# A change to a kernel

A Trainium2 kernel in Tile. Each change is traced through the code before it is run; then its result is given, and at the end why.

## The inputs

From the reference program:

~~~python
D_MODEL = 1024
BATCH = 1
SEQ = 512
DEPTH = 2
GRID_W = 64
CTX_LEN = 256
N_BRANCH = 4
BRANCH_W = D_MODEL // 4
HEAD_DIM = 64
MLA_HEADS = 4
MLA_NOPE = 64
MLA_ROPE = 32
MLA_V = 64
MLA_Q_RANK = 256
MLA_KV_RANK = 128
SWA_Q_HEADS = 4
SWA_KV_HEADS = 2
WINDOW = 128
SWA_BLOCK = 128
AXA_Q_HEADS = 4
AXA_KV_HEADS = 2
LRU_WIDTH = BRANCH_W
LRU_BLOCKS = 4
LRU_BLOCK = LRU_WIDTH // LRU_BLOCKS
LRU_C = 8.0
CONV_W = 4
CONV_LEFT = 2
Q_BLOCK = 128
ROPE_THETA = 10000.0
RMS_EPS = 1e-6
NEG_INF = -1e30
IN_SIZES = (MLA_Q_RANK, MLA_KV_RANK, MLA_ROPE,
            SWA_Q_HEADS * HEAD_DIM, SWA_KV_HEADS * HEAD_DIM, SWA_KV_HEADS * HEAD_DIM,
            AXA_Q_HEADS * HEAD_DIM, AXA_KV_HEADS * HEAD_DIM, AXA_KV_HEADS * HEAD_DIM,
            LRU_WIDTH,
            N_BRANCH * BRANCH_W,
            N_BRANCH * D_MODEL)
IN_COLS = sum(IN_SIZES)
kernel_name = 'hybrid_parallel_mla_swa_axial_rglru_dit'
~~~

The reference program's inputs, by name, type and shape:

~~~text
x: float32 [1, 512, 1024]
c: float32 [1, 1024]
ctx: float32 [1, 256, 1024]
c_ctx: float32 [1024]
w_mod: float32 [2, 1024, 3072]
b_mod: float32 [2, 3072]
norm_w: float32 [2, 1024]
w_in: float32 [2, 1024, 6816]
mla_cq_norm: float32 [2, 256]
mla_ckv_norm: float32 [2, 128]
mla_w_uq: float32 [2, 256, 384]
mla_w_ukv: float32 [2, 128, 512]
mla_q_norm: float32 [2, 96]
mla_k_norm: float32 [2, 96]
swa_q_norm: float32 [2, 64]
swa_k_norm: float32 [2, 64]
swa_sink: float32 [2, 4]
axa_q_norm: float32 [2, 64]
axa_k_norm: float32 [2, 64]
lru_conv_w: float32 [2, 4, 256]
lru_conv_b: float32 [2, 256]
lru_w_r: float32 [2, 2, 4, 64, 64]
lru_b_r: float32 [2, 2, 256]
lru_w_i: float32 [2, 2, 4, 64, 64]
lru_b_i: float32 [2, 2, 256]
lru_lambda: float32 [2, 2, 256]
w_branch: float32 [2, 4, 256, 1024]
w_out: float32 [2, 1024, 1024]
~~~

## The kernel

This version passes the check below. Parts that the changes do not touch are left out, as marked.

~~~python
import numpy as np
import concourse.bass as bass
from concourse import mybir
from concourse.masks import make_identity
F32 = mybir.dt.float32
F32R = mybir.dt.float32r
BF16 = mybir.dt.bfloat16
AF = mybir.ActivationFunctionType
ALU = mybir.AluOpType
AX = mybir.AxisListType
PSUM = bass.MemoryType.PSUM
DRAM = bass.MemoryType.DRAM
DEPTH, D, SEQ, CTX, GRID_W = 2, 1024, 512, 256, 64
TOK = SEQ + CTX
NXT, NT = SEQ // 128, TOK // 128
KT = D // 128
EPS = 1e-6
MLA, SWA, AXA, LRU = 0, 1, 2, 3
# ... lines 19 to 21 left out
RV_MQ, RV_MK, RV_SQ, RV_SK, RV_AQ, RV_AK, RV_SINK, RV_N = 0, 96, 192, 256, 320, 384, 448, 452
TB_CH, TB_SH, TB_CM, TB_SM, TB_N = 0, 256, 512, 640, 768
def slot_names():
    s = []
    for j in range(2):
        s += [('lru', j, h) for h in range(2)]
# ... lines 28 to 34 stand in the diff
        s += [('mrg', f, h) for h in range(2)]
    for b in range(4):
        s += [('br', b, fp) for fp in range(4)]
    for f in range(8):
        s += [('out', f, h) for h in range(2)]
    return {n: i for i, n in enumerate(s)}
SLOT = slot_names()
NS = len(SLOT)
def body(tc, xT, c2, ccol, wmod, wmod0, pvec, rvec, tabs, wall, out):
# ... lines 44 to 47 left out
    with st:
        cst = st.enter_context(tc.tile_pool(name="cst", bufs=1))
        wp = st.enter_context(tc.tile_pool(name="wp", bufs=5))
        sb = st.enter_context(tc.tile_pool(name="sb", bufs=1))
        tp = st.enter_context(tc.tile_pool(name="tp", bufs=2))
        dp = st.enter_context(tc.tile_pool(name="dp", bufs=1, space=DRAM))
        pg = st.enter_context(tc.tile_pool(name="pg", bufs=2, space=PSUM))
        ps = st.enter_context(tc.tile_pool(name="ps", bufs=1, space=PSUM))
# ... lines 56 to 62 stand in the diff
            return sb.tile([128, TOK], F32, name=name, tag="g3", bufs=4)
        def gt3(name):
            return sb.tile([128, TOK], F32, name=name, tag="gt", bufs=3)
        def gps(name):
            return pg.tile([128, 512], F32, name=name, tag="g")
        def tps(name):
            return pt.tile([128, 512], F32, name=name, tag="t")
# ... lines 70 to 96 left out
        with contextlib.nullcontext():
# ... lines 98 to 110 left out
            for n in (15, 13, 11, 9, 7, 5, 3, 1):
                dve.tensor_tensor(out=ab, in0=ab, in1=u, op=ALU.mult)
                dve.tensor_scalar(out=ab, in0=ab, scalar1=1.0 / n, scalar2=None, op0=ALU.add)
            dve.scalar_tensor_tensor(out=ab, in0=ab, scalar=2.0, in1=s, op0=ALU.mult, op1=ALU.mult)
            dve.tensor_tensor(out=ab, in0=ab, in1=r, op=ALU.add)
            dve.tensor_scalar(out=sp2, in0=ab, scalar1=2.0, scalar2=None, op0=ALU.mult)
# ... lines 117 to 134 stand in the diff
            t = cst.tile([128, 16], F32, name="scol")
            th = tp.tile([128, 16], F32, name="scolt", tag="sm5")
            sp.dma_start(out=t, in_=ccol)
            act.activation(out=th, in_=t, func=AF.Tanh, scale=0.5)
            act.activation(out=th, in_=th, func=AF.Identity, scale=0.5, bias=half_b[:, 0:1])
# ... lines 140 to 163 left out
        def scale1(l, f):
            if 8 <= f < 16:
                k = f - 8
                dve.tensor_scalar(out=s1[l][:, k, :], in0=mod[l][:, f, :], scalar1=1.0,
                                  scalar2=pv[:, PV_NORM + 8 * l + k:PV_NORM + 8 * l + k + 1],
                                  op0=ALU.add, op1=ALU.mult)
# ... lines 170 to 176 stand in the diff
                act.activation(out=th, in_=th, func=AF.Identity, scale=0.5, bias=half_b[:, 0:1])
                dve.tensor_tensor(out=t, in0=t, in1=th, op=ALU.mult)
                ts.append(t)
            return ts
        def modvec(l, f, sc, tile_fn, both=True):
            w = tile_fn(f"wm{l}_{f}")
# ... lines 183 to 186 left out
            for i in range(2 if both else 1):
                dst = junk if (both and i == 0) else w
# ... lines 189 to 198 left out
        SEGS = [(0, SEQ), (SEQ, CTX)]
        def sumsq(xk, k, state):
# ... lines 201 to 203 left out
            else:
                sq = p4("sq")
                act.activation(out=sq[:, :TOK], in_=xk, func=AF.Square)
                pool.tensor_tensor(out=state['acc'], in0=state['acc'], in1=sq[:, :TOK], op=ALU.add)
        def rstd_bcast(state):
            acc = state['acc']
# ... lines 210 to 223 left out
            h = sb.tile([128, 2, TOK], F32R, name=f"hx{l}_{k}", tag="hx", bufs=8)
# ... lines 225 to 232 left out
        def fgemm(l, key, hx, segs):
            ws = [wload(l, key + (h,)) for h in range(2)]
            res = []
            for o, n in segs:
                p = gps("fg")
                for k in range(KT):
                    w = ws[k // 4]
                    c = (k % 4) * 128
                    mm3(p[:, :n], (w[0][:, c:c + 128], w[1][:, c:c + 128]),
                        (hx[k][:, 0, o:o + n], hx[k][:, 1, o:o + n]), k == 0, k == KT - 1)
                res.append(p)
            return res
        def tload(l, g, n=256):
            return [wload(l, (g, i), 2 * n) for i in range(4)]
        def tgemm(p, ws, n, hx, t):
# ... lines 248 to 255 stand in the diff
        def head_norm(raw, T, H, Dh, gain, rope):
            G = T * H
            N = G * Dh
            r3 = raw.rearrange("p (g d) -> p g d", g=G)
            sq = tp.tile([128, 512], F32, name="hn_sq", tag="sa", bufs=1)
            act.activation(out=sq[:, :N], in_=raw, func=AF.Square)
            ss = tp.tile([128, 8], F32, name="hn_ss", tag="hss", bufs=3)
# ... lines 263 to 266 left out
            if rope is not None:
# ... lines 268 to 271 left out
                tail = r3[:, :, Dh - R:Dh].rearrange("p (t h) d -> p t h d", t=T)
# ... lines 273 to 275 left out
                sinb = sin.rearrange("p (t d) -> p t d", t=T).unsqueeze(2).to_broadcast([128, T, H, R])
                pool.tensor_tensor(out=v2[:, :, :, :hR], in0=tail[:, :, :, hR:], in1=sinb[:, :, :, :hR], op=ALU.mult)
                pool.tensor_tensor(out=v2[:, :, :, hR:], in0=tail[:, :, :, :hR], in1=sinb[:, :, :, hR:], op=ALU.mult)
                dve.tensor_tensor(out=v1, in0=tail, in1=cosb, op=ALU.mult)
                dve.tensor_tensor(out=tail, in0=v1, in1=v2, op=ALU.add)
        def raw_tile(name):
# ... lines 282 to 300 stand in the diff
            rope = lambda t: (cosh[:, t * 64:t * 64 + 128], sinh[:, t * 64:t * 64 + 128], 64) if t < NXT else None
            def kv_tail(ta, kr):
                tk = slice(ta * 128, ta * 128 + 256)
                kd = tp.tile([128, 512], F32, name="kdup", tag="sb", bufs=1)
                dve.tensor_copy(out=kd.rearrange("p (g e d) -> p g e d", g=4, e=2),
                                in_=kr.rearrange("p (g d) -> p g d", g=4).unsqueeze(2).to_broadcast([128, 4, 2, 64]))
                tr = gps("kt")
                for e in range(2):
                    for j in range(2):
                        c = (2 * j + e) * 128
                        pe.transpose(tr[:, c:c + 128], kd[:, (2 * e + j) * 128:(2 * e + j) * 128 + 128], ident)
                for j in range(2):
                    src = tr[:, j * 256:j * 256 + 256]
                    act.activation(out=kT[j][:, 0, tk], in_=src, func=AF.Copy)
                    dve.tensor_tensor(out=kT[j][:, 1, tk], in0=src, in1=kT[j][:, 0, tk].bitcast(F32), op=ALU.subtract)
            def q_tail(ta, qr):
                tk = slice(ta * 128, ta * 128 + 256)
                tr = gps("qt")
                for e in range(2):
                    for j in range(2):
                        c = (2 * j + e) * 128
                        pe.transpose(tr[:, c:c + 128], qr[:, (2 * e + j) * 128:(2 * e + j) * 128 + 128], ident)
                for j in range(2):
                    src = tr[:, j * 256:j * 256 + 256]
                    act.activation(out=qT[j][0:64, 0, tk], in_=src[0:64], func=AF.Copy)
                    act.activation(out=qT[j][64:128, 1, tk], in_=src[64:128], func=AF.Copy)
                    dve.tensor_tensor(out=qT[j][64:128, 0, tk], in0=src[0:64],
# ... lines 328 to 361 stand in the diff
                pend.pop(0)()
        def attn_pair(smm, t0, nl, scale, negsink, sink, v, vh, done):
            L = (nl + 2) * 128
            c0 = 512 - 128 * nl
# ... lines 366 to 414 left out
        def gqa_attn(j, t, qT, kT, v, y, window, negsink, sink):
            tq = slice(t * 128, t * 128 + 128)
            if t >= NXT:
                t0, nl = 0, 0
            elif window:
                t0 = max(t - 1, 0)
                nl = min(t + 1, NXT - 1) - t0 + 1
            else:
                t0, nl = 0, NXT
            def smm(o, i, k0, n):
                masks = []
                if window and k0 < SEQ:
                    masks = [(a, b) for a, b in ((t - 1, 0), (t + 1, 128)) if t0 <= a < t0 + nl]
                for w in range(2):
                    pe.matmul(out=o, lhsT=qT[j][:, i, tq], rhs=kT[j][:, w, k0:k0 + n], start=(w == 0),
                              stop=(w == 1 and not masks), skip_group_check=True)
                for e, (a, b) in enumerate(masks):
                    pe.matmul(out=o[:, (a - t0) * 128:(a - t0) * 128 + 128], lhsT=identb, rhs=maskb[:, b:b + 128],
                              start=False, stop=(e == len(masks) - 1), skip_group_check=True)
            def done(o):
# ... lines 435 to 457 stand in the diff
            kro = tp.tile([128, NT, 32], F32, name="kro", tag="kro", bufs=1)
            def tail(ta, raw, m, isq):
                tk = slice(ta * 128, ta * 128 + 256)
                tr = gps("ct")
                M = m // 128
                for kk in range(M):
                    for e in range(2):
                        pe.transpose(tr[:, (2 * kk + e) * 128:(2 * kk + e) * 128 + 128],
                                     raw[:, e * m + kk * 128:e * m + kk * 128 + 128], ident)
                for kk in range(M):
                    src = tr[:, kk * 256:kk * 256 + 256]
                    g = pv[:, PV_CQ + 2 * l + kk:PV_CQ + 2 * l + kk + 1] if isq else pv[:, PV_CKV + l:PV_CKV + l + 1]
                    hi, lo = (cqT[0][:, kk, tk], cqT[1][:, kk, tk]) if isq else (ckT[:, 0, tk], ckT[:, 1, tk])
# ... lines 471 to 519 stand in the diff
                    for e in range(2):
                        pe.transpose(tr[0:96, (2 * h + e) * 128:(2 * h + e) * 128 + 128],
                                     raw[:, (2 * e + h) * 96:(2 * e + h) * 96 + 96], ident)
# ... lines 523 to 536 stand in the diff
                for e in range(2):
                    act.activation(out=k4[:, e, :, 0:64], in_=p4d[:, e, 0], func=AF.Copy)
# ... lines 539 to 559 stand in the diff
                c = (k % 4) * 128
                for j in range(2):
                    w = ws[j][k // 4]
                    for (o, n), p in zip(SEGS, zs[j]):
                        mm3(p[:, :n], (w[0][:, c:c + 128], w[1][:, c:c + 128]),
                            (hx[k][:, 0, o:o + n], hx[k][:, 1, o:o + n]), k == 0, k == KT - 1)
            X12 = []
            for j in range(2):
# ... lines 568 to 573 left out
                for (o, n), p in zip(SEGS, z):
                    dve.tensor_scalar(out=u[:, o:o + n], in0=p[:, :n], scalar1=cw(2),
                                      scalar2=pv[:, PV_CB + 2 * l + j:PV_CB + 2 * l + j + 1], op0=ALU.mult, op1=ALU.add)
                    for tap, a, b, c, d in ((0, 2, n, 0, n - 2), (1, 1, n, 0, n - 1), (3, 0, n - 1, 1, n)):
                        dve.scalar_tensor_tensor(out=u[:, o + a:o + b], in0=p[:, c:d], scalar=cw(tap),
# ... lines 579 to 585 stand in the diff
                cs = slice(512 * d, 512 * d + 512)
                raw = g3("lgr")[:, :512]
# ... lines 588 to 599 stand in the diff
                    def gate(g, dst):
                        w = (wh, wl)
                        c = (4 * d + 2 * g + j) * 128
                        for o, n in SEGS:
                            p = tps("lg")
                            mm3(p[:, :n], (w[0][:, c:c + 128], w[1][:, c:c + 128]), (X2[:, 0, o:o + n], X2[:, 1, o:o + n]), True, True)
                            act.activation(out=dst[:, o:o + n], in_=p[:, :n], func=AF.Tanh, scale=0.5,
                                           bias=hb[:, 8 * g + ci:8 * g + ci + 1])
# ... lines 608 to 619 left out
                    if d == 0:
                        dve.tensor_tensor_scan(out=H[:, SEQ:], data0=T3[:, SEQ:], data1=T4[:, SEQ:], initial=0.0,
                                               op0=ALU.mult, op1=ALU.add)
                        dve.tensor_tensor_scan(out=H[:, :SEQ], data0=T3[:, :SEQ], data1=T4[:, :SEQ],
                                               initial=H[:, TOK - 1:TOK], op0=ALU.mult, op1=ALU.add)
                    else:
# ... lines 626 to 641 stand in the diff
            for j in range(2):
# ... lines 643 to 678 stand in the diff
            for o, n in segs:
                p = gps("og")
                for k in range(KT):
                    w = ws[k // 4]
# ... lines 683 to 689 left out
        sc = cond()
# ... lines 691 to 699 left out
        for l in range(DEPTH):
            last = l == DEPTH - 1
            segs = SEGS[:1] if last else SEGS
            qtiles = [0, 1, 2, 3] if last else [4, 5, 0, 1, 2, 3]
            hx = []
            for k in range(KT):
                if l == 0:
                    if k % 4 == 0:
                        modvec_pe(0, 2 + k // 4, scol)
                    modvec(0, k, sc, big)
                hx.append(make_hx(l, k, xt[k // 2][:, k % 2, :], rb))
# ... lines 711 to 743 stand in the diff
                t = big(f"xn{l}{fp}")
                n0 = segs[-1][0] + segs[-1][1]
                for e in range(2):
                    xr = g3("xr")
                    sp.dma_start(out=xr[:, :n0], in_=(xT if l == 0 else xs)[fp][:, e, :n0])
                    f = 2 * fp + e
                    p = outproj(l, f, mix, segs)
# ... lines 751 to 756 stand in the diff
                    sp.dma_start(out=out[fp], in_=t[:, :, :SEQ])
                else:
                    sp.dma_start(out=xs[fp], in_=t)
                nxt.append(t)
# ... lines 761 to 778 left out
    return np.ascontiguousarray(np.concatenate(parts, axis=1))
def _layout(i):
# ... lines 781 to 794 left out
    wall = np.zeros((DEPTH, NS, 128, 512), f)
# ... lines 796 to 811 left out
    wb = i['w_branch'].reshape(DEPTH, 4, 2, 128, 4, 2, 128)
    for b in range(4):
        for fp in range(4):
            wall[:, SLOT[('br', b, fp)]] = wb[:, b, :, :, fp].transpose(0, 2, 3, 1, 4).reshape(DEPTH, 128, 512)
    uq = i['mla_w_uq'].reshape(DEPTH, 2, 128, 2, 192)
# ... lines 817 to 823 stand in the diff
                for e in range(2):
                    c = (2 * g + j) * 128 + e * 64
                    wall[:, SLOT[('lg', d)], e * 64:e * 64 + 64, c:c + 64] = i[name][:, d, 2 * j + e]
    ccol = np.stack([i['c'][0], i['c_ctx']]).reshape(2, KT, 128).transpose(2, 1, 0).reshape(128, 16)
    wmod0 = i['w_mod'][0].reshape(KT, 128, 6, 512).transpose(2, 1, 0, 3).reshape(6, 128, 4096)
    return [xc, c2, ccol, wmod, wmod0, pvec, rvec, _tables(), wall]
def kernel(**inputs):
# ... lines 831 to 836 left out
    for name, a in zip(names, _layout({k: np.asarray(v) for k, v in inputs.items()})):
        a = np.ascontiguousarray(a)
        arrays[f"in_{name}_dram"] = a
        args.append(nc.dram_tensor(f"in_{name}_dram", a.shape, mybir.dt.from_np(a.dtype), kind="ExternalInput").ap())
    args.append(nc.dram_tensor("out_0_dram", (4, 128, 2, SEQ), F32, kind="ExternalOutput").ap())
# ... lines 842 to 846 left out
~~~

## The check

Each version is built for the chip and then run in the instruction-level simulator with its race detector on. The run must end, and the outputs must be finite and agree with the reference within bounds. A version can fail by a data race, a semaphore race, a deadlock, NaN or inf, wrong values, a read of memory that it has not written, or a refusal by the build. The simulator fills memory that was never written with NaN and refuses most reads of bytes that still belong to an earlier tile. Tile gives a tile its slot at its first write; tiles of one tag take their slots in the order in which the code first writes them, while other ready work may be reordered; a deadlock over slots is found when the kernel is built. The race detector takes semaphore waits and drains, with what follows from them, as order. Queue order serves between TensorE's matmuls and transposes, except in the row-tile case below; on another engine it does not order a compute instruction's write after an earlier compute instruction's read, whatever the distance. It also counts as data races, when nothing orders them, two engines on one PSUM bank and 32-partition quadrant, reads included; two matmuls from different row tiles of one tiling mode into one bank and quadrant; and two Pool instructions in which different Q7 cores both read or both write the same 16 partitions, the cores being counted from each operand's start partition. A wait on an engine's compute instruction covers its earlier compute instructions. Most reads of SBUF or PSUM bytes last written under another tensor's name are refused, padding included.

## Change 1, to the kernel above

~~~diff
--- before.py
+++ after.py
@@ -28,7 +28,7 @@
     for g in ('sq', 'skv', 'aq', 'akv', 'cq', 'ckv'):
         s += [(g, i) for i in range(4)]
     s += [('lg', h) for h in range(2)]
-    s += [('uq', hp) for hp in range(2)] + [('ukv',)]
+    s += [('uq', hp) for hp in range(2)] + [('ukv', hp) for hp in range(2)]
     for f in range(8):
         s += [('gate', f, h) for h in range(2)]
     for f in range(32):
@@ -56,7 +56,7 @@
         pt = st.enter_context(tc.tile_pool(name="pt", bufs=2, space=PSUM))
         pv_ = st.enter_context(tc.tile_pool(name="pv", bufs=1, space=PSUM))
         def big(name, dt=F32):
-            return sb.tile([128, 2, TOK], dt, name=name, tag="b6", bufs=11)
+            return sb.tile([128, 2, TOK], dt, name=name, tag="b6", bufs=15)
         def p4(name, dt=F32):
             return sb.tile([128, 1024], dt, name=name, tag="p4", bufs=2)
         def g3(name):
@@ -117,18 +117,17 @@
             dve.tensor_scalar(out=sp4, in0=ab, scalar1=-4.0, scalar2=None, op0=ALU.mult)
             dve.tensor_scalar(out=hb, in0=pv[:, PV_BR:PV_BR + 16], scalar1=0.5, scalar2=None, op0=ALU.mult)
         def wload(l, key, n=512):
-            rw = wp.tile([128, 512], F32, name="wraw", tag="wr", bufs=2)
-            lo = wp.tile([128, 512], F32R, name="wlo", tag="wl", bufs=4)
-            raw = rw[:, :n]
+            raw = wp.tile([128, 512], F32, name="wraw", tag="wr", bufs=2)[:, :n]
             sp.dma_start(out=raw, in_=wall[l, SLOT[key], :, :n])
             hi = wp.tile([128, 512], F32R, name="whi", tag="wh", bufs=4)
+            lo = wp.tile([128, 512], F32R, name="wlo", tag="wl", bufs=4)
             act.activation(out=hi[:, :n], in_=raw, func=AF.Copy)
             pool.tensor_tensor(out=lo[:, :n], in0=raw, in1=hi[:, :n].bitcast(F32), op=ALU.subtract)
             return hi, lo
         def mm3(o, a, b, first, last):
-            pe.matmul(out=o, lhsT=a[0], rhs=b[0], start=first, stop=False)
-            pe.matmul(out=o, lhsT=a[1], rhs=b[0], start=False, stop=False)
-            pe.matmul(out=o, lhsT=a[0], rhs=b[1], start=False, stop=last)
+            pe.matmul(out=o, lhsT=a[0], rhs=b[0], start=first, stop=False, skip_group_check=True)
+            pe.matmul(out=o, lhsT=a[1], rhs=b[0], start=False, stop=False, skip_group_check=True)
+            pe.matmul(out=o, lhsT=a[0], rhs=b[1], start=False, stop=last, skip_group_check=True)
         half_b = cst.tile([128, 1], F32, name="half_b")
         dve.memset(half_b, 0.5)
         def silu_col():
@@ -170,7 +169,7 @@
         def cond():
             ts = []
             for i in range(2):
-                t = sb.tile([128, 1024], F32, name=f"sc{i}", tag="y", bufs=4)
+                t = sb.tile([128, 1024], F32, name=f"sc{i}", tag="b6", bufs=15)
                 sp.dma_start(out=t, in_=c2[:, i])
                 th = p4(f"scth{i}")
                 act.activation(out=th, in_=t, func=AF.Tanh, scale=0.5)
@@ -248,8 +247,10 @@
             for k in range(KT):
                 w = ws[k // 2]
                 c = (k % 2) * n
-                mm3(p, (hx[k][:, 0, t * 128:t * 128 + 128], hx[k][:, 1, t * 128:t * 128 + 128]),
-                    (w[0][:, c:c + n], w[1][:, c:c + n]), k == 0, k == KT - 1)
+                for e in range(2):
+                    tk = slice((t + e) * 128, (t + e) * 128 + 128)
+                    mm3(p[:, e * 256:e * 256 + n], (hx[k][:, 0, tk], hx[k][:, 1, tk]),
+                        (w[0][:, c:c + n], w[1][:, c:c + n]), k == 0 and e == 0, k == KT - 1)
         def rstd(ss, H, n):
             pool.tensor_scalar(out=ss[:, :H], in0=ss[:, :H], scalar1=1.0 / n, scalar2=EPS, op0=ALU.mult, op1=ALU.add)
             pool.tensor_tensor(out=ss[:, :H], in0=ss[:, :H], in1=mhalf.to_broadcast([128, H]), op=ALU.pow)
@@ -282,19 +283,23 @@
             return tp.tile([128, 512], F32, name=name, tag="raw", bufs=3)
         tails = []
         LAG = 2
-        def unit(tail, lag=LAG):
+        def unit(tail=lambda: None, lag=LAG):
             tails.append(tail)
             while len(tails) > lag:
                 tails.pop(0)()
         def flush():
             while tails:
                 tails.pop(0)()
+        def run(*lists):
+            steps = [((i + 0.5) / len(x), j, f) for j, x in enumerate(lists) for i, f in enumerate(x)]
+            for _, _, f in sorted(steps, key=lambda e: e[:2]):
+                f()
         PAIRS = (4, 0, 2)
         def split_v(v, ta, p, T=2):
             for e in range(T):
                 act.activation(out=v[:, ta + e, :, 0:64], in_=p[:, e], func=AF.Copy)
                 dve.tensor_tensor(out=v[:, ta + e, :, 64:128], in0=p[:, e], in1=v[:, ta + e, :, 0:64].bitcast(F32), op=ALU.subtract)
-        def gqa_prep(l, hx, qg, kg, gq, gk, qtiles, then, mid):
+        def gqa_prep(l, hx, qg, kg, gq, gk, qtiles):
             qT = [big(f"qT{l}{qg}{j}", F32R) for j in range(2)]
             kT = [big(f"kT{l}{qg}{j}", F32R) for j in range(2)]
             v = big(f"v{l}{qg}", F32R).rearrange("p a b -> p (a b)").rearrange("p (t h d) -> p t h d", t=NT, h=2)
@@ -328,34 +333,29 @@
                                       in1=qT[j][0:64, 0, tk].bitcast(F32), op=ALU.subtract)
                     dve.tensor_tensor(out=qT[j][0:64, 1, tk], in0=src[64:128],
                                       in1=qT[j][64:128, 1, tk].bitcast(F32), op=ALU.subtract)
-            w = tload(l, kg)
-            for ta in PAIRS:
+            wt = {}
+            def kv(ta):
+                if kg not in wt:
+                    wt[kg] = tload(l, kg)
                 p = gps("tg")
-                for e in range(2):
-                    tgemm(p[:, e * 256:e * 256 + 256], w, 256, hx, ta + e)
+                tgemm(p, wt[kg], 256, hx, ta)
                 kr = raw_tile("kraw")[:, :256]
                 p3 = p.rearrange("p (t n) -> p t n", t=2)
                 act.activation(out=kr.rearrange("p (t n) -> p t n", t=2), in_=p3[:, :, 0:128], func=AF.Copy)
                 split_v(v, ta, p3[:, :, 128:256].rearrange("p t (h d) -> p t h d", h=2))
                 head_norm(kr, 2, 2, 64, gk, rope(ta))
-                unit(lambda ta=ta, kr=kr: kv_tail(ta, kr))
-            if mid is not None:
-                mid()
-            w = tload(l, qg)
-            for ta in PAIRS:
-                if ta not in qtiles:
-                    continue
+                unit(lambda: kv_tail(ta, kr))
+            def q(ta):
+                if qg not in wt:
+                    wt[qg] = tload(l, qg)
                 p = gps("tg")
-                for e in range(2):
-                    tgemm(p[:, e * 256:e * 256 + 256], w, 256, hx, ta + e)
+                tgemm(p, wt[qg], 256, hx, ta)
                 qr = raw_tile("qraw")
                 act.activation(out=qr, in_=p, func=AF.Copy)
                 head_norm(qr, 2, 4, 64, gq, rope(ta))
-                def tail(ta=ta, qr=qr):
-                    q_tail(ta, qr)
-                    if ta == 2:
-                        then(qT, kT, v)
-                unit(tail)
+                unit(lambda: q_tail(ta, qr))
+            steps = [lambda ta=ta: kv(ta) for ta in PAIRS] + [lambda ta=ta: q(ta) for ta in PAIRS if ta in qtiles]
+            return steps, (qT, kT, v)
         pend = []
         def attn_flush():
             while pend:
@@ -435,23 +435,20 @@
                 tm = tp.tile([128, 256], F32, name="pvt", tag="pvt", bufs=1)
                 act.activation(out=tm[0:64, 0:128], in_=o[64:128, 0:128], func=AF.Copy)
                 act.activation(out=tm[64:128, 0:128], in_=o[0:64, 128:256], func=AF.Copy)
-                dve.tensor_tensor(out=y[0:64, j, tq], in0=o[0:64, 0:128], in1=tm[0:64, 0:128], op=ALU.add)
-                dve.tensor_tensor(out=y[64:128, j, tq], in0=o[64:128, 128:256], in1=tm[64:128, 0:128], op=ALU.add)
+                dve.tensor_tensor(out=tm[0:64, 0:128], in0=o[0:64, 0:128], in1=tm[0:64, 0:128], op=ALU.add)
+                dve.tensor_tensor(out=tm[64:128, 0:128], in0=o[64:128, 128:256], in1=tm[64:128, 0:128], op=ALU.add)
+                pool.tensor_tensor(out=y[:, j, tq], in0=y[:, j, tq], in1=tm[:, 0:128], op=ALU.mult)
             attn_pair(smm, t0, nl, 0.125, negsink, sink, v, j, done)
-        def gqa(l, hx, br, gates, qtiles, rv, before=None):
-            qg, kg, gq, gk = gates
-            y = sb.tile([128, 2, TOK], F32, name=f"y{l}{br}", tag="y", bufs=4)
-            def attend(qT, kT, v):
-                for j in range(2):
-                    for t in qtiles:
-                        sk = ns = None
-                        if br == SWA:
-                            sk = rv[:, RV_SINK + 2 * j:RV_SINK + 2 * j + 2]
-                            ns = rv[:, RV_N + 2 * j:RV_N + 2 * j + 2]
-                        gqa_attn(j, t, qT, kT, v, y, br == SWA, ns, sk)
-                attn_flush()
-            gqa_prep(l, hx, qg, kg, gq, gk, qtiles, attend, before)
-            return y
+        def gqa(l, hx, br, names, qtiles, rv, y):
+            qg, kg, gq, gk = names
+            prep, (qT, kT, v) = gqa_prep(l, hx, qg, kg, gq, gk, qtiles)
+            def step(j, t):
+                sk = ns = None
+                if br == SWA:
+                    sk = rv[:, RV_SINK + 2 * j:RV_SINK + 2 * j + 2]
+                    ns = rv[:, RV_N + 2 * j:RV_N + 2 * j + 2]
+                gqa_attn(j, t, qT, kT, v, y, br == SWA, ns, sk)
+            return prep, [lambda j=j, t=t: step(j, t) for j in range(2) for t in qtiles]
         def mla_c(l, hx, qtiles):
             cqT = [big(f"cqT{l}{i}", F32R) for i in range(2)]
             ckT = big(f"ckT{l}", F32R)
@@ -471,49 +468,46 @@
                     act.activation(out=hi, in_=src, func=AF.Copy, scale=g)
                     dve.scalar_tensor_tensor(out=lo, in0=src, scalar=g, in1=hi.bitcast(F32),
                                              op0=ALU.mult, op1=ALU.subtract)
-            for g, n, m in (('ckv', 160, 128), ('cq', 256, 256)):
+            wt = {}
+            def step(g, n, m, ta):
                 isq = g == 'cq'
-                w = tload(l, g, n)
-                for ta in PAIRS:
-                    if isq and ta not in qtiles:
-                        continue
-                    p = gps("tg")
-                    for e in range(2):
-                        tgemm(p[:, e * 256:e * 256 + n], w, n, hx, ta + e)
-                    p3 = p.rearrange("p (t n) -> p t n", t=2)
-                    raw = raw_tile("craw")[:, :2 * m]
-                    r3 = raw.rearrange("p (t n) -> p t n", t=2)
-                    act.activation(out=r3, in_=p3[:, :, :m], func=AF.Copy)
-                    if not isq:
-                        act.activation(out=kro[:, ta:ta + 2, :], in_=p3[:, :, 128:160], func=AF.Copy)
-                    sq = tp.tile([128, 512], F32, name="hn_sq", tag="sa", bufs=1)
-                    ss = tp.tile([128, 8], F32, name="hn_ss", tag="hss", bufs=3)
-                    act.activation(out=sq[:, :2 * m], in_=raw, func=AF.Square)
-                    dve.reduce_sum(out=ss[:, :2], in_=sq[:, :2 * m].rearrange("p (t n) -> p t n", t=2), axis=AX.X)
-                    rstd(ss, 2, m)
-                    dve.tensor_tensor(out=r3, in0=r3, in1=ss[:, :2].unsqueeze(2).to_broadcast([128, 2, m]), op=ALU.mult)
-                    unit(lambda ta=ta, raw=raw, m=m, isq=isq: tail(ta, raw, m, isq))
-            return cqT, ckT, kro
-        def mla_pair(l, hp, cqT, ckT, kro, qtiles, rv, wukv, y):
-            wuq = wload(l, ('uq', hp), 384)
+                if g not in wt:
+                    wt[g] = tload(l, g, n)
+                p = gps("tg")
+                tgemm(p, wt[g], n, hx, ta)
+                p3 = p.rearrange("p (t n) -> p t n", t=2)
+                raw = raw_tile("craw")[:, :2 * m]
+                r3 = raw.rearrange("p (t n) -> p t n", t=2)
+                act.activation(out=r3, in_=p3[:, :, :m], func=AF.Copy)
+                if not isq:
+                    act.activation(out=kro[:, ta:ta + 2, :], in_=p3[:, :, 128:160], func=AF.Copy)
+                sq = tp.tile([128, 512], F32, name="hn_sq", tag="sa", bufs=1)
+                ss = tp.tile([128, 8], F32, name="hn_ss", tag="hss", bufs=3)
+                act.activation(out=sq[:, :2 * m], in_=raw, func=AF.Square)
+                dve.reduce_sum(out=ss[:, :2], in_=sq[:, :2 * m].rearrange("p (t n) -> p t n", t=2), axis=AX.X)
+                rstd(ss, 2, m)
+                dve.tensor_tensor(out=r3, in0=r3, in1=ss[:, :2].unsqueeze(2).to_broadcast([128, 2, m]), op=ALU.mult)
+                unit(lambda: tail(ta, raw, m, isq))
+            return ([lambda ta=ta: step('ckv', 160, 128, ta) for ta in PAIRS],
+                    [lambda ta=ta: step('cq', 256, 256, ta) for ta in PAIRS if ta in qtiles], (cqT, ckT, kro))
+        def mla_pair(l, hp, cqT, ckT, kro, qtiles, rv, y):
+            wt = {}
             qh, ql, kh, kl = [big(f"m{n}{l}{hp}", F32R) for n in ('qh', 'ql', 'kh', 'kl')]
             v = big(f"mv{l}{hp}", F32R).rearrange("p a b -> p (a b)").rearrange("p (t h d) -> p t h d", t=NT, h=2)
             rope = lambda t: (cosm[:, t * 32:t * 32 + 64], sinm[:, t * 32:t * 32 + 64], 32) if t < NXT else None
-            def attend():
-                for a in range(0, len(qtiles), 2):
-                    for h in range(2):
-                        ta = qtiles[a]
-                        def smm(o, i, k0, n, ta=ta, h=h):
-                            tq = slice((ta + i) * 128, (ta + i) * 128 + 128)
-                            mm3(o, (qh[0:96, h, tq], ql[0:96, h, tq]), (kh[0:96, h, k0:k0 + n], kl[0:96, h, k0:k0 + n]), True, True)
-                        def done(o, ta=ta, h=h):
-                            tm = tp.tile([128, 256], F32, name="pvt", tag="pvt", bufs=1)
-                            me, ot = (slice(0, 64), slice(64, 128)) if h == 0 else (slice(64, 128), slice(0, 64))
-                            act.activation(out=tm[me], in_=o[ot], func=AF.Copy)
-                            dve.tensor_tensor(out=y[me, hp, ta * 128:ta * 128 + 256], in0=o[me], in1=tm[me], op=ALU.add)
-                        attn_pair(smm, 0, NXT if ta < NXT else 0, 96.0 ** -0.5, None, None, v, h, done)
-                attn_flush()
-            def tail(ta, raw, hi, lo, last):
+            def attend(ta, h):
+                def smm(o, i, k0, n):
+                    tq = slice((ta + i) * 128, (ta + i) * 128 + 128)
+                    mm3(o, (qh[0:96, h, tq], ql[0:96, h, tq]), (kh[0:96, h, k0:k0 + n], kl[0:96, h, k0:k0 + n]), True, True)
+                def done(o):
+                    tm = tp.tile([128, 256], F32, name="pvt", tag="pvt", bufs=1)
+                    me, ot = (slice(0, 64), slice(64, 128)) if h == 0 else (slice(64, 128), slice(0, 64))
+                    act.activation(out=tm[me], in_=o[ot], func=AF.Copy)
+                    yy = y[me, hp, ta * 128:ta * 128 + 256]
+                    dve.tensor_tensor(out=tm[me], in0=o[me], in1=tm[me], op=ALU.add)
+                    pool.tensor_tensor(out=yy, in0=yy, in1=tm[me], op=ALU.mult)
+                attn_pair(smm, 0, NXT if ta < NXT else 0, 96.0 ** -0.5, None, None, v, h, done)
+            def tail(ta, raw, hi, lo):
                 tk = slice(ta * 128, ta * 128 + 256)
                 tr = gps("mt")
                 for h in range(2):
@@ -523,14 +517,15 @@
                 src = tr[0:96, :].rearrange("p (h n) -> p h n", h=2)
                 act.activation(out=hi[0:96, :, tk], in_=src, func=AF.Copy)
                 dve.tensor_tensor(out=lo[0:96, :, tk], in0=src, in1=hi[0:96, :, tk].bitcast(F32), op=ALU.subtract)
-                if last:
-                    attend()
-            for ta in PAIRS:
+            def kv(ta):
+                if 'k' not in wt:
+                    wt['k'] = wload(l, ('ukv', hp), 256)
+                w = wt['k']
                 p = gps("ukv")
                 for e in range(2):
                     tk = slice((ta + e) * 128, (ta + e) * 128 + 128)
                     mm3(p[:, e * 256:e * 256 + 256], (ckT[:, 0, tk], ckT[:, 1, tk]),
-                        (wukv[0][:, hp * 256:hp * 256 + 256], wukv[1][:, hp * 256:hp * 256 + 256]), True, True)
+                        (w[0][:, :256], w[1][:, :256]), True, True)
                 p4d = p.rearrange("p (t c h d) -> p t c h d", t=2, c=2, h=2)
                 kr = raw_tile("mkraw")[:, :384]
                 k4 = kr.rearrange("p (t h d) -> p t h d", t=2, h=2)
@@ -539,21 +534,28 @@
                     pool.tensor_copy(out=k4[:, e, :, 64:96], in_=kro[:, ta + e:ta + e + 1, :].to_broadcast([128, 2, 32]))
                 split_v(v, ta, p4d[:, :, 1])
                 head_norm(kr, 2, 2, 96, rv[:, RV_MK:RV_MK + 96], rope(ta))
-                unit(lambda ta=ta, kr=kr: tail(ta, kr, kh, kl, False))
-                if ta not in qtiles:
-                    continue
+                unit(lambda: tail(ta, kr, kh, kl))
+            def q(ta):
+                if 'q' not in wt:
+                    wt['q'] = wload(l, ('uq', hp), 384)
+                w = wt['q']
                 p = gps("uq")
                 for e in range(2):
                     tk = slice((ta + e) * 128, (ta + e) * 128 + 128)
                     for kk in range(2):
                         mm3(p[:, e * 192:e * 192 + 192], (cqT[0][:, kk, tk], cqT[1][:, kk, tk]),
-                            (wuq[0][:, kk * 192:kk * 192 + 192], wuq[1][:, kk * 192:kk * 192 + 192]), kk == 0, kk == 1)
+                            (w[0][:, kk * 192:kk * 192 + 192], w[1][:, kk * 192:kk * 192 + 192]), kk == 0, kk == 1)
                 qr = raw_tile("mqraw")[:, :384]
                 act.activation(out=qr, in_=p[:, 0:384], func=AF.Copy)
                 head_norm(qr, 2, 2, 96, rv[:, RV_MQ:RV_MQ + 96], rope(ta))
-                unit(lambda ta=ta, qr=qr: tail(ta, qr, qh, ql, ta == 2))
+                unit(lambda: tail(ta, qr, qh, ql))
+            prep = []
+            for ta in PAIRS:
+                prep.append(lambda ta=ta: kv(ta))
+                if ta in qtiles:
+                    prep.append(lambda ta=ta: q(ta))
+            return prep, [lambda ta=ta, h=h: attend(ta, h) for ta in qtiles[::2] for h in range(2)]
         def lru(l, hx):
-            y = sb.tile([128, 2, TOK], F32, name=f"y{l}{LRU}", tag="y", bufs=4)
             ws = [[wload(l, ('lru', j, h)) for h in range(2)] for j in range(2)]
             zs = [[mk("lz") for _ in SEGS] for mk in (gps, tps)]
             for k in range(KT):
@@ -579,7 +581,7 @@
                                                  in1=u[:, o + a:o + b], op0=ALU.mult, op1=ALU.add)
                 act.activation(out=X2[:, 0, :], in_=u, func=AF.Copy)
                 pool.tensor_tensor(out=X2[:, 1, :], in0=u, in1=X2[:, 0, :].bitcast(F32), op=ALU.subtract)
-            return y, X12
+            return X12
         def lru_scan(l, y, X12):
             wl, wh = p4("lgl", F32R), p4("lgh", F32R)
             for d in range(2):
@@ -588,12 +590,14 @@
                 sp.dma_start(out=raw, in_=wall[l, SLOT[('lg', d)]])
                 act.activation(out=wh[:, cs], in_=raw, func=AF.Copy)
                 pool.tensor_tensor(out=wl[:, cs], in0=raw, in1=wh[:, cs].bitcast(F32), op=ALU.subtract)
-            for j in range(2):
+            X34 = {}
+            def step(j, d):
                 X1, X2 = X12[j]
                 u = X1[:, 0, :]
-                X3 = big(f"lx3_{l}{j}")
-                X4 = big(f"lx4_{l}{j}")
-                for d in range(2):
+                if d == 0:
+                    X34[j] = big(f"lx3_{l}{j}"), big(f"lx4_{l}{j}")
+                X3, X4 = X34[j]
+                if True:
                     T1, T2, T3, T4 = X1[:, 1, :], X3[:, 0, :], X3[:, 1, :], X4[:, 0, :]
                     H = y[:, j, :] if d == 0 else X4[:, 1, :]
                     ci = 4 * l + 2 * d + j
@@ -626,16 +630,13 @@
                         dve.tensor_tensor_scan(out=H[:, ::-1], data0=T3[:, ::-1], data1=T4[:, ::-1], initial=0.0,
                                                op0=ALU.mult, op1=ALU.add)
                         dve.tensor_tensor(out=y[:, j, :], in0=y[:, j, :], in1=H, op=ALU.add)
-        def gate(l, br, hx, y, segs):
-            N = segs[-1][0] + segs[-1][1]
-            for j in range(2):
-                z = fgemm(l, ('gate', 2 * br + j), hx, segs)
-                t = gt3("gt")
-                for (o, n), p in zip(segs, z):
-                    act.activation(out=t[:, o:o + n], in_=p[:, :n], func=AF.Tanh, scale=0.5)
-                    dve.scalar_tensor_tensor(out=t[:, o:o + n], in0=t[:, o:o + n], scalar=1.0, in1=p[:, :n],
-                                             op0=ALU.add, op1=ALU.mult)
-                unit(lambda j=j, t=t: pool.tensor_tensor(out=y[:, j, :N], in0=t[:, :N], in1=y[:, j, :N], op=ALU.mult))
+            return [lambda j=j, d=d: step(j, d) for j in range(2) for d in range(2)]
+        def gate(l, br, j, hx, dst, segs):
+            z = fgemm(l, ('gate', 2 * br + j), hx, segs)
+            for (o, n), p in zip(segs, z):
+                act.activation(out=dst[:, o:o + n], in_=p[:, :n], func=AF.Tanh, scale=0.5)
+                dve.scalar_tensor_tensor(out=dst[:, o:o + n], in0=dst[:, o:o + n], scalar=1.0, in1=p[:, :n],
+                                         op0=ALU.add, op1=ALU.mult)
         def ysplit(l, br, y, segs):
             hi, lo = big(f"yh{l}{br}", F32R), big(f"yl{l}{br}", F32R)
             N = segs[-1][0] + segs[-1][1]
@@ -643,36 +644,42 @@
                 act.activation(out=hi[:, j, :N], in_=y[:, j, :N], func=AF.Copy)
                 dve.tensor_tensor(out=lo[:, j, :N], in0=y[:, j, :N], in1=hi[:, j, :N].bitcast(F32), op=ALU.subtract)
             return hi, lo
-        def merge(l, fp, hx, yb, segs, order, extra):
+        def merge(l, b, first, hx, yb, segs, acc, mix, extra):
             N = segs[-1][0] + segs[-1][1]
-            acc = [g3("acc") for f in range(2)]
-            for bi, b in enumerate(order):
-                w = None
-                for f in range(2):
-                    z = fgemm(l, ('mrg', b * 8 + fp * 2 + f), hx, segs)
-                    if w is None:
-                        w = wload(l, ('br', b, fp))
-                    t = gt3("mt")
-                    for (o, n), p in zip(segs, z):
-                        act.activation(out=t[:, o:o + n], in_=p[:, :n], func=AF.Tanh, scale=0.5)
-                    for o, n in segs:
-                        p = tps("pj")
-                        for kk in range(2):
-                            c = (f * 2 + kk) * 128
-                            mm3(p[:, :n], (w[0][:, c:c + 128], w[1][:, c:c + 128]),
-                                (yb[b][0][:, kk, o:o + n], yb[b][1][:, kk, o:o + n]), kk == 0, kk == 1)
-                        dst = acc[f][:, o:o + n] if bi == 0 else t[:, o:o + n]
-                        dve.scalar_tensor_tensor(out=dst, in0=t[:, o:o + n], scalar=1.0, in1=p[:, :n],
-                                                 op0=ALU.add, op1=ALU.mult)
-                    extra()
-                    if bi:
-                        pool.tensor_tensor(out=acc[f][:, :N], in0=acc[f][:, :N], in1=t[:, :N], op=ALU.add)
-            mk = (lambda n: sb.tile([128, 2, TOK], F32R, name=n, tag="y", bufs=4)) if fp < 2 else (lambda n: big(n, F32R))
-            hi, lo = mk(f"mh{l}{fp}"), mk(f"ml{l}{fp}")
-            for f in range(2):
-                act.activation(out=hi[:, f, :N], in_=acc[f][:, :N], func=AF.Copy)
-                dve.tensor_tensor(out=lo[:, f, :N], in0=acc[f][:, :N], in1=hi[:, f, :N].bitcast(F32), op=ALU.subtract)
-            return hi, lo
+            wb = {}
+            def step(f):
+                fp, e = f // 2, f % 2
+                z = fgemm(l, ('mrg', b * 8 + f), hx, segs)
+                if e == 0:
+                    wb[0] = wload(l, ('br', b, fp))
+                    if first:
+                        acc[fp] = big(f"acc{l}{fp}")
+                w = wb[0]
+                a = acc[fp][:, e, :]
+                t = gt3("mt")
+                for (o, n), p in zip(segs, z):
+                    act.activation(out=t[:, o:o + n], in_=p[:, :n], func=AF.Tanh, scale=0.5)
+                for o, n in segs:
+                    p = tps("pj")
+                    for kk in range(2):
+                        c = (e * 2 + kk) * 128
+                        mm3(p[:, :n], (w[0][:, c:c + 128], w[1][:, c:c + 128]),
+                            (yb[b][0][:, kk, o:o + n], yb[b][1][:, kk, o:o + n]), kk == 0, kk == 1)
+                    dst = a[:, o:o + n] if first else t[:, o:o + n]
+                    dve.scalar_tensor_tensor(out=dst, in0=t[:, o:o + n], scalar=1.0, in1=p[:, :n],
+                                             op0=ALU.add, op1=ALU.mult)
+                extra()
+                extra()
+                if not first:
+                    pool.tensor_tensor(out=a[:, :N], in0=a[:, :N], in1=t[:, :N], op=ALU.add)
+                if mix is not None:
+                    if e == 0:
+                        mix.append((big(f"mh{l}{fp}", F32R), big(f"ml{l}{fp}", F32R)))
+                    hi, lo = mix[fp]
+                    act.activation(out=hi[:, e, :N], in_=a[:, :N], func=AF.Copy)
+                    dve.tensor_tensor(out=lo[:, e, :N], in0=a[:, :N], in1=hi[:, e, :N].bitcast(F32), op=ALU.subtract)
+                unit()
+            return [lambda f=f: step(f) for f in range(8)]
         def outproj(l, f, mix, segs):
             ws = [wload(l, ('out', f, h)) for h in range(2)]
             res = []
@@ -711,33 +718,60 @@
             rv = tp.tile([128, RV_N + 4], F32, name=f"rv{l}", tag="rv", bufs=1)
             sp.dma_start(out=rv[:, :RV_N], in_=rvec[l])
             dve.tensor_scalar(out=rv[:, RV_N:RV_N + 4], in0=rv[:, RV_SINK:RV_SINK + 4], scalar1=-1.0, scalar2=None, op0=ALU.mult)
-            ys, yb = {}, {}
-            ys[LRU], X12 = lru(l, hx)
-            ys[SWA] = gqa(l, hx, SWA, ('sq', 'skv', rv[:, RV_SQ:RV_SQ + 64], rv[:, RV_SK:RV_SK + 64]), qtiles, rv,
-                          lambda: lru_scan(l, ys[LRU], X12))
-            ys[AXA] = gqa(l, hx, AXA, ('aq', 'akv', rv[:, RV_AQ:RV_AQ + 64], rv[:, RV_AK:RV_AK + 64]), qtiles, rv)
-            gate(l, LRU, hx, ys[LRU], segs)
-            gate(l, SWA, hx, ys[SWA], segs)
-            c3 = mla_c(l, hx, qtiles)
-            ys[MLA] = sb.tile([128, 2, TOK], F32, name=f"y{l}{MLA}", tag="y", bufs=4)
-            wukv = wload(l, ('ukv',))
-            mla_pair(l, 0, *c3, qtiles, rv, wukv, ys[MLA])
-            gate(l, AXA, hx, ys[AXA], segs)
-            mla_pair(l, 1, *c3, qtiles, rv, wukv, ys[MLA])
-            gate(l, MLA, hx, ys[MLA], segs)
-            flush()
-            order = (LRU, SWA, AXA, MLA)
-            for b in order:
-                yb[b] = ysplit(l, b, ys[b], segs)
+            N = segs[-1][0] + segs[-1][1]
+            ys = {b: big(f"y{l}{b}") for b in range(4)}
+            yb, acc, mix = {}, {}, []
             todo = []
-            if l == 0:
-                sc = cond()
-                todo = [(0, f) for f in range(16, 24)] + [(1, f) for f in range(24)]
             def extra():
                 if todo:
                     a, f = todo.pop(0)
                     modvec(a, f, sc, p4, both=a == 0 or f < 16)
-            mix = [merge(l, fp, hx, yb, segs, order, extra) for fp in range(4)]
+            def gates(b):
+                def step(j):
+                    gate(l, b, j, hx, ys[b][:, j, :], segs)
+                    unit()
+                return [lambda j=j: step(j) for j in range(2)]
+            def branch(b):
+                yb[b] = ysplit(l, b, ys[b], segs)
+                return merge(l, b, b == SWA, hx, yb, segs, acc, mix if b == LRU else None, extra)
+            sw, sw_at = gqa(l, hx, SWA, ('sq', 'skv', rv[:, RV_SQ:RV_SQ + 64], rv[:, RV_SK:RV_SK + 64]), qtiles, rv, ys[SWA])
+            ax, ax_at = gqa(l, hx, AXA, ('aq', 'akv', rv[:, RV_AQ:RV_AQ + 64], rv[:, RV_AK:RV_AK + 64]), qtiles, rv, ys[AXA])
+            run(sw)
+            run(gates(SWA))
+            run(sw_at, ax + gates(AXA))
+            attn_flush()
+            m1 = branch(SWA)
+            ckv, cq, c3 = mla_c(l, hx, qtiles)
+            run(ckv)
+            run(ax_at, m1[:6] + cq + gates(MLA))
+            attn_flush()
+            m2 = branch(AXA)
+            p0, p0_at = mla_pair(l, 0, *c3, qtiles, rv, ys[MLA])
+            run(p0, m1[6:])
+            flush()
+            run(p0_at, m2[:3])
+            attn_flush()
+            p1, p1_at = mla_pair(l, 1, *c3, qtiles, rv, ys[MLA])
+            run(p1, m2[3:5])
+            flush()
+            run(p1_at, m2[5:])
+            attn_flush()
+            X12 = lru(l, hx)
+            m3 = branch(MLA)
+            scan = lru_scan(l, ys[LRU], X12)
+            run(scan, m3[:5])
+            gl = []
+            for j in range(2):
+                t = gt3("gl")
+                gate(l, LRU, j, hx, t, segs)
+                pool.tensor_tensor(out=ys[LRU][:, j, :N], in0=ys[LRU][:, j, :N], in1=t[:, :N], op=ALU.mult)
+            run(m3[5:])
+            m4 = branch(LRU)
+            if l == 0:
+                sc = cond()
+                todo += [(0, f) for f in range(16, 24)] + [(1, f) for f in range(24)]
+            run(m4)
+            flush()
             nxt = []
             state = {}
             for fp in range(4):
@@ -751,6 +785,8 @@
                     for i, (o, n) in enumerate(segs):
                         dve.scalar_tensor_tensor(out=t[:, e, o:o + n], in0=p[i][:, :n], scalar=mod[l][:, 16 + f, i:i + 1],
                                                  in1=xr[:, o:o + n], op0=ALU.mult, op1=ALU.add)
+                    extra()
+                    extra()
                     if not last:
                         sumsq(t[:, e, :], f, state)
                 if last:
@@ -817,7 +853,9 @@
     for hp in range(2):
         wall[:, SLOT[('uq', hp)], :, :384] = uq[:, :, :, hp].transpose(0, 2, 1, 3).reshape(DEPTH, 128, 384)
     ukv = i['mla_w_ukv'].reshape(DEPTH, 128, 2, 2, 2, 64)
-    wall[:, SLOT[('ukv',)]] = ukv.transpose(0, 1, 2, 4, 3, 5).reshape(DEPTH, 128, 512)
+    ukv = ukv.transpose(0, 1, 2, 4, 3, 5).reshape(DEPTH, 128, 512)
+    for hp in range(2):
+        wall[:, SLOT[('ukv', hp)], :, :256] = ukv[:, :, hp * 256:hp * 256 + 256]
     for d in range(2):
         for g, name in enumerate(('lru_w_r', 'lru_w_i')):
             for j in range(2):
~~~

### Trace

1. The hunks in diff order.
- Slot names: `ukv` becomes two slabs.
- `big`: tag "b6" goes from 11 to 15 buffers.
- `wload`: tags wr (2), wh (4) and wl (4) keep their counts; only the allocation order changes. `mm3` gains `skip_group_check`.
- `cond`: `sc` tiles move from tag "y" to "b6".
- `tgemm`: now computes both token halves in one bank.
- `unit`, `run`: empty tails, and a merge of step lists by fraction.
- `gqa_prep`, `gqa`, `mla_c`, `mla_pair`, `lru_scan`: become lists of steps, with weights cached in `wt` in `gqa_prep`, `mla_c` and `mla_pair`.
- Attention `done`: multiplies into a pre-gated `y` on Pool.
- `gate`, `merge`: one step per j or f; `acc` is four b6 tiles; the branch weight is cached in `wb`.
- Main loop: a new interleaving. Host `_layout`: `ukv` halves.

2. Space. The b6 slot is 2*768*4 = 6144 bytes. Before: 11 of b6 plus 4 of "y" = 15. After: 15 of b6, with "y" gone from every printed place. The `sc` tiles are 4096 bytes and fit. The total is unchanged.

3. `tgemm` accumulation. Is the second half's group started properly? `k == 0 and e == 0` sets the start flag only on the first matmul in the bank. That clears the bits of the whole 2 KiB bank on the written quadrants, as the Trainium skill's PSUM page states. The e=1 columns 256.. then find clear bits and overwrite; later passes add. The columns are disjoint (n = 256 or 160), so the sums are right.

4. `done` for the GQA branches. `tm[0:64, 0:128]` and `tm[64:128, 0:128]` are both written by ACT, then by DVE, before Pool reads `tm[:, 0:128]`. All Pool operands are SBUF. `y` is first written by `gate`: `run(gates(SWA))` precedes `sw_at`, `gates(AXA)` precedes `ax_at`, and `gates(MLA)` precedes `p0_at`. Segments cover the query tiles in both layers. The order y*gate is sound, since gating is a product per element.

5. Host `ukv`. Columns `hp * 256` to +256 land in columns 0..255 of each slab, and `kv` reads `w[0][:, :256]`. The values match the old slice.

6. b6 in layer 0. At `run(ax_at, m1[:6] + cq + gates(MLA))`: AXA q/k/v 5, ys[AXA] 1, yb[SWA] 2, c3 3, acc 3, ys[MLA] 1 = 15. That fits exactly. Afterwards the five AXA tiles go and yb[AXA] replaces ys[AXA], giving 11.

7. `run(p0, m1[6:])`. The fractions are sixths and halves: kv4, q4, m1[6], kv0, q0, kv2, m1[7], q2. The two tails left over are empty ones from `gates(MLA)`. v is the 12th b6 tile, acc[3] the 13th, and kh and kl (tail k4, popped by m1[6]) the 14th and 15th. The tail of q4, popped in kv0, wants qh as the 16th. Does this deadlock? yb[SWA] is freed by m1[7], later in code. The stuck tail holds one "g" slot through `tr`. The other g slot still serves q0, kv2 and m1[7]: seg 0's tanh can free it before seg 1 is written. No further b6 first write but that of ql, in the same tail, stands in between. So ready work can pass, and this place need not hang.

8. Weight slots there (wh has 4). At m1[6] k, q, ws0 and ws1 = 4; the br slab follows when ws is done. At m1[7], k has had its last use in kv2, so q, br, ws0 and ws1 = 4. This fits, but with nothing spare.

9. `run(p0_at, m2[:3])`. Steps f = 0, 1, 2. At f=2, `if e == 0: wb[0] = wload(l, ('br', b, fp))` loads the slab for fp=1. Its other reader is f=3, through `w = wb[0]`. f=3 is not in this list; it is the first of `m2[3:5]`. So one wh slot and one wl slot stay held into the next run. Attention steps load no weights in the printed lines.

10. `run(p1, m2[3:5])`. The order is again kv4, q4, m2[3], kv0, q0, kv2, m2[4], q2, since on the tie at 0.25 list 0 goes first. kv4 loads `wt['k']` (slot 2), q4 loads `wt['q']` (slot 3). m2[3] runs `fgemm`, whose `ws = [wload(l, key + (h,)) for h in range(2)]` needs two: ws0 takes slot 4 and ws1 has none.

11. Who could free a wh slot for ws1?
- br: released after m2[3]'s "pj" products and its last reader. Those matmuls themselves need only `yb` and `w`, so could they run early and free br? They write `tps` tiles, tag "t", which is separate from "g".

12. That path is real and must be followed. `w` is read only by the pj matmuls of f=2 and f=3. For f=3, segments 0 and 1 each take a `tps` slot (2 buffers), and the f=2 ones are drained normally. The pj matmuls depend on yb[AXA] and br, both ready, and not on `z`. So a scheduler free to move ready work past `fgemm` on TensorE can issue them, release br, and give ws1 its slot. If PE order were strict, the hang would be certain. The stated rule allows other ready work to be reordered; first writes within one tag keep code order, and no later "t" tile is in the way.

13. The other holders. k needs kv0 and kv2, which need "g" slots. `fgemm` can put seg 0 and seg 1 in both g slots after the ws0 half (k 0..3), so kv0's `p` cannot start. q is in the same position. ws0 itself is needed by both segments. So br is the exit followed here, and it rests on whether its release is ordered before ws1's request. Releases depend on all accessors, and those accessors can all become ready, so the exit is open to a scheduler that looks past the stalled gemm.

14. Does that exit serve both wh and wl? Each pj `mm3` reads `w[0]` and `w[1]`, so both are freed together. wr has two slots, and its ws1 tile waits only for the ACT and Pool splits. Step m2[4] then finds k released after kv2, leaving q, ws0 and ws1, then br.

15. Later. For p1, b6 has yb[AXA] 2, c3 3, acc 4, ys[MLA] 1 and p1's 5 = 15. yb[SWA] is gone after m1[7], and p0's tiles after `attn_flush`. In the LRU phase c3 and p1 are gone: X12 (at most a few), yb[MLA] 2, yb[AXA] 2, acc 4, ys[LRU] 1 and X34 leave room. In m4, mix adds 8 to acc 4 and yb[LRU] 2 = 14; `cond` asks for 2 `sc` tiles before them, making 8 before mix begins. acc[fp] is freed after its f pair, so mix grows by 2 while acc shrinks by 1: 4+2+2 = 8, then 10, 11, 12, 13. This fits.

16. Weighing. Arithmetic, PSUM bits, operands and space close. The open risk is slots: b6 oversubscribed in p0 (step 7), and five wh slabs wanted in p1 (step 10). Both need later ready work to overtake a stalled tile, the second for instance through pj matmuls traced after the very gemm that stalls. Two such tight places in each layer make a slot deadlock at build the leading failure, though the printed lines leave an exit if the scheduler overtakes freely.

Verdict before the run: it deadlocks (chance of passing: 47 in 100).

### Result

The version passed the check.

## Why change 1 passed

A near version read memory that it had not written, or went out of bounds:

~~~text
RuntimeError: Attempt to read data for sbuf tensor mod1_103 (id: 16) accessed memory that's uninitialized
~~~

From that version to this one:

~~~diff
--- before.py
+++ after.py
@@ -670,4 +670,5 @@
                                              op0=ALU.add, op1=ALU.mult)
                 extra()
+                extra()
                 if not first:
                     pool.tensor_tensor(out=a[:, :N], in0=a[:, :N], in1=t[:, :N], op=ALU.add)
~~~

The near version broke in the number of `extra()` calls. The main loop, right after `sc = cond()`, fills `todo` with 8 + 24 = 32 pairs, and each call pops one. `run(m4)` has eight steps with two calls each: 16, which cover (0, 16..23) and (1, 0..7). The output loop runs 4 × 2 times with two calls each: 16 more, which cover (1, 8..23). That is 32 in all, with nothing left over.

The near version lacks one `extra()` in `merge`. Its `m4` makes 8 calls, which just fill (0, 16..23) before layer 0 reads them; the output loop pops 16 more, (1, 0..15). The pairs (1, 16..23) stay in `todo`, and layer 1 starts with `todo = []`, so they are lost. The message names a never-written read in `mod1_103`. Likely that is layer 1's `scalar=mod[l][:, 16 + f, i:i + 1]`; the message does not name the instruction.

The deciding rule, that bytes never written must as a rule not be read, comes from the check and the message; the count comes from the code. The old kernel had one call per f in 4 × 8 merge passes, also 32.

The trace's slot worries did not stop the build.

On a chip. No chip run of this version is shown, and a pass in the simulator leaves that open.

The trace in hindsight. Step 16 went wrong: "a slot deadlock at build the leading failure". Steps 7 and 12 to 14 had already found exits by ready work: `m1[7]` releasing yb[SWA], and the "pj" matmuls releasing br. The stated rule allows that reordering, so those findings pointed to a build that succeeds.

"Two such tight places in each layer" is also false. With layer 1's `qtiles = [0, 1, 2, 3]`, q4 is absent. At `m2[3]` only br, k, ws0 and ws1 are wanted: four wh slabs. In `p0`, the first qh write comes from the tail popped after `m1[7]`'s work, so yb[SWA] has no later reader in code order.

No step counted `extra()`, although `todo`, its filling and both pairs of calls are printed. Step 15 passed through `cond` and `m4` counting only b6, and left out the four `xn` tiles; mix 8, sc 2 and xn 4 make 14 of 15, which fits. Step 15 also counts yb[AXA] in the LRU phase, although `run(p1_at, m2[5:])` holds its last readers and comes before `lru` in code order.

To carry over. When a change restructures loops that drain a work list, count the calls against the list's length and against the first read of each result. When a slot count exceeds the buffers, an exit through ready work that the reordering rule allows should weigh against a deadlock forecast, and each layer's tile list needs its own count.
